# Latent attention: softmax denominator accumulation moved wholly onto GpSimd

A Trainium2 kernel in raw Bass, reviewed for correctness before it was run.

## The reference

~~~python
import math
import jax, jax.numpy as jnp
from jax import lax
import numpy as np
D_MODEL = 1024
BATCH = 1
SEQ = 2048
DEPTH = 2
BLOCK = 128
MLA_HEADS = 6
MLA_Q_RANK = 192
MLA_KV_RANK = 128
MLA_NOPE = 64
MLA_ROPE = 32
MLA_V = 64
DIFF_HEADS = 4
DIFF_QK = 32
DIFF_V = 64
SWA_HEADS = 6
SWA_KV_HEADS = 2
SWA_DIM = 64
WINDOW = 128
W_MLA = MLA_HEADS * MLA_V
W_DIFF = DIFF_HEADS * DIFF_V
W_SWA = SWA_HEADS * SWA_DIM
D_MIX = W_MLA + W_DIFF + W_SWA
IN_SIZES = (MLA_Q_RANK, MLA_KV_RANK, MLA_ROPE,
            DIFF_HEADS * 2 * DIFF_QK, DIFF_HEADS * 2 * DIFF_QK, W_DIFF,
            W_SWA, SWA_KV_HEADS * SWA_DIM, SWA_KV_HEADS * SWA_DIM,
            D_MIX)
D_IN = sum(IN_SIZES)
REL_BUCKETS = 32
REL_MAX_DIST = 128
BIAS_HEADS = DIFF_HEADS + SWA_HEADS
ROPE_THETA = 10000.0
DEEPNORM_ALPHA = (2 * DEPTH) ** 0.25
DEEPNORM_BETA = (8 * DEPTH) ** -0.25
kernel_name = "hymba_style_mla_diff_swa_encoder"
def rms_norm(x, g, eps=1e-6):
    xf = x.astype(jnp.float32)
    y = xf * lax.rsqrt(jnp.mean(xf * xf, axis=-1, keepdims=True) + eps)
    return (y * g.astype(jnp.float32)).astype(x.dtype)
def layer_norm(x, g, b, eps=1e-5):
    xf = x.astype(jnp.float32)
    mu = jnp.mean(xf, axis=-1, keepdims=True)
    var = jnp.mean(jnp.square(xf - mu), axis=-1, keepdims=True)
    y = (xf - mu) * lax.rsqrt(var + eps) * g.astype(jnp.float32) + b.astype(jnp.float32)
    return y.astype(x.dtype)
def t5_bucket(rel):
    half = REL_BUCKETS // 2
    max_exact = half // 2
    ret = jnp.where(rel > 0, half, 0)
    n = jnp.abs(rel)
    nf = jnp.maximum(n, 1).astype(jnp.float32)
    large = max_exact + (jnp.log(nf / max_exact) / math.log(REL_MAX_DIST / max_exact)
                         * (half - max_exact)).astype(jnp.int32)
    large = jnp.minimum(large, half - 1)
    return ret + jnp.where(n < max_exact, n, large)
def rope(x, pos):
    half = x.shape[-1] // 2
    freqs = ROPE_THETA ** (-jnp.arange(half, dtype=jnp.float32) / half)
    ang = pos.astype(jnp.float32)[:, None] * freqs[None, :]
    cos = jnp.cos(ang)[None, :, None, :]
    sin = jnp.sin(ang)[None, :, None, :]
    xf = x.astype(jnp.float32)
    x1, x2 = xf[..., :half], xf[..., half:]
    return jnp.concatenate([x1 * cos - x2 * sin, x2 * cos + x1 * sin], axis=-1).astype(x.dtype)
def to_blocks(t):
    b, s = t.shape[:2]
    return jnp.moveaxis(t.reshape(b, s // BLOCK, BLOCK, *t.shape[2:]), 1, 0)
def from_blocks(t):
    nb, b = t.shape[:2]
    return jnp.moveaxis(t, 0, 1).reshape(b, nb * BLOCK, *t.shape[3:])
def mla_attention(c_q, c_kv, k_rope_in, q_norm, kv_norm, w_uq, w_ukv, pos):
    b, s, _ = c_q.shape
    q = (rms_norm(c_q, q_norm) @ w_uq).reshape(b, s, MLA_HEADS, MLA_NOPE + MLA_ROPE)
    q_nope = q[..., :MLA_NOPE]
    q_rope = rope(q[..., MLA_NOPE:], pos)
    kv = (rms_norm(c_kv, kv_norm) @ w_ukv).reshape(b, s, MLA_HEADS, MLA_NOPE + MLA_V)
    k_nope, v = kv[..., :MLA_NOPE], kv[..., MLA_NOPE:]
    k_rope = rope(k_rope_in[:, :, None, :], pos)[:, :, 0, :]
    scale = 1.0 / math.sqrt(MLA_NOPE + MLA_ROPE)
    def block(args):
        qn, qr = args
        sc = (jnp.einsum('bqhd,bkhd->bhqk', qn, k_nope)
              + jnp.einsum('bqhr,bkr->bhqk', qr, k_rope))
        p = jax.nn.softmax(sc.astype(jnp.float32) * scale, axis=-1)
        return jnp.einsum('bhqk,bkhd->bqhd', p.astype(v.dtype), v)
    o = lax.map(block, (to_blocks(q_nope), to_blocks(q_rope)))
    return from_blocks(o).reshape(b, s, W_MLA)
def diff_attention(q, k, v, lam_vecs, subln, rel_bias, lam_init):
    b, s, _ = q.shape
    nb = s // BLOCK
    q = q.reshape(b, s, DIFF_HEADS, 2, DIFF_QK)
    k = k.reshape(b, s, DIFF_HEADS, 2, DIFF_QK)
    v = v.reshape(b, s, DIFF_HEADS, DIFF_V)
    lv = lam_vecs.astype(jnp.float32)
    lam = jnp.exp(jnp.sum(lv[0] * lv[1])) - jnp.exp(jnp.sum(lv[2] * lv[3])) + lam_init
    table = rel_bias[:, :DIFF_HEADS].T.astype(jnp.float32)
    kpos = jnp.arange(s, dtype=jnp.int32)
    scale = 1.0 / math.sqrt(DIFF_QK)
    def block(args):
        qb, bi = args
        qpos = bi * BLOCK + jnp.arange(BLOCK, dtype=jnp.int32)
        bias = table[:, t5_bucket(kpos[None, :] - qpos[:, None])]
        sc = jnp.einsum('bqhmd,bkhmd->bmhqk', qb, k).astype(jnp.float32) * scale + bias[None, None]
        p = jax.nn.softmax(sc, axis=-1)
        a = p[:, 0] - lam * p[:, 1]
        return jnp.einsum('bhqk,bkhd->bqhd', a.astype(v.dtype), v)
    o = from_blocks(lax.map(block, (to_blocks(q), jnp.arange(nb, dtype=jnp.int32))))
    o = rms_norm(o, subln) * (1.0 - lam_init)
    return o.reshape(b, s, W_DIFF)
def swa_attention(q, k, v, sink, rel_bias):
    b, s, _ = q.shape
    nb = s // BLOCK
    grp = SWA_HEADS // SWA_KV_HEADS
    q = q.reshape(b, nb, BLOCK, SWA_KV_HEADS, grp, SWA_DIM)
    pad = ((0, 0), (BLOCK, BLOCK), (0, 0), (0, 0))
    def windows(t):
        tb = jnp.pad(t.reshape(b, s, SWA_KV_HEADS, SWA_DIM), pad).reshape(
            b, nb + 2, BLOCK, SWA_KV_HEADS, SWA_DIM)
        return jnp.concatenate([tb[:, :-2], tb[:, 1:-1], tb[:, 2:]], axis=2)
    kw, vw = windows(k), windows(v)
    rel = (jnp.arange(3 * BLOCK, dtype=jnp.int32) - BLOCK)[None, :] - jnp.arange(BLOCK, dtype=jnp.int32)[:, None]
    table = rel_bias[:, DIFF_HEADS:].T.astype(jnp.float32)
    bias = table[:, t5_bucket(rel)].reshape(SWA_KV_HEADS, grp, BLOCK, 3 * BLOCK)
    kpos = (jnp.arange(nb, dtype=jnp.int32)[:, None] * BLOCK - BLOCK
            + jnp.arange(3 * BLOCK, dtype=jnp.int32)[None, :])
    mask = (jnp.abs(rel) <= WINDOW)[None] & ((kpos >= 0) & (kpos < s))[:, None, :]
    scale = 1.0 / math.sqrt(SWA_DIM)
    sc = jnp.einsum('bnqgrd,bnkgd->bngrqk', q, kw).astype(jnp.float32) * scale + bias[None, None]
    sc = jnp.where(mask[None, :, None, None], sc, -jnp.inf)
    sink_l = sink.astype(jnp.float32).reshape(SWA_KV_HEADS, grp)[None, None, :, :, None, None]
    m = jnp.maximum(jnp.max(sc, axis=-1, keepdims=True), sink_l)
    p = jnp.exp(sc - m)
    p = p / (jnp.sum(p, axis=-1, keepdims=True) + jnp.exp(sink_l - m))
    o = jnp.einsum('bngrqk,bnkgd->bnqgrd', p.astype(vw.dtype), vw)
    return o.reshape(b, s, W_SWA)
def hybrid_layer(x, w_in, q_norm, kv_norm, w_uq, w_ukv, lam_vecs, subln, sink,
                 rel_bias, w_out, ln_g, ln_b, pos, lam_init):
    h = x @ w_in
    split_points = np.cumsum(IN_SIZES)[:-1].tolist()
    c_q, c_kv, k_r, dq, dk, dv, sq, sk, sv, gate = jnp.split(h, split_points, axis=-1)
    o = jnp.concatenate([
        mla_attention(c_q, c_kv, k_r, q_norm, kv_norm, w_uq, w_ukv, pos),
        diff_attention(dq, dk, dv, lam_vecs, subln, rel_bias, lam_init),
        swa_attention(sq, sk, sv, sink, rel_bias),
    ], axis=-1)
    y = (o * jax.nn.silu(gate)) @ w_out
    return layer_norm(DEEPNORM_ALPHA * x + y, ln_g, ln_b)
def setup_inputs(seed: int = 0) -> dict:
    key = jax.random.key(seed)
    ks = jax.random.split(key, 14)
    f32 = jnp.float32
    nrm = lambda k, shape, sc: jax.random.normal(k, shape, f32) * sc
    return {
        "x": nrm(ks[0], (BATCH, SEQ, D_MODEL), 1.0),
        "w_in": nrm(ks[1], (DEPTH, D_MODEL, D_IN), D_MODEL ** -0.5),
        "mla_q_norm": 1.0 + nrm(ks[2], (DEPTH, MLA_Q_RANK), 0.02),
        "mla_kv_norm": 1.0 + nrm(ks[3], (DEPTH, MLA_KV_RANK), 0.02),
        "mla_w_uq": nrm(ks[4], (DEPTH, MLA_Q_RANK, MLA_HEADS * (MLA_NOPE + MLA_ROPE)), MLA_Q_RANK ** -0.5),
        "mla_w_ukv": nrm(ks[5], (DEPTH, MLA_KV_RANK, MLA_HEADS * (MLA_NOPE + MLA_V)), MLA_KV_RANK ** -0.5),
        "diff_lambda": nrm(ks[6], (DEPTH, 4, DIFF_QK), 0.1),
        "diff_subln": 1.0 + nrm(ks[7], (DEPTH, DIFF_V), 0.02),
        "swa_sink": nrm(ks[8], (DEPTH, SWA_HEADS), 0.5),
        "rel_bias": nrm(ks[9], (REL_BUCKETS, BIAS_HEADS), 0.3),
        "w_out": nrm(ks[10], (DEPTH, D_MIX, D_MODEL), DEEPNORM_BETA * D_MIX ** -0.5),
        "ln_g": 1.0 + nrm(ks[11], (DEPTH, D_MODEL), 0.02),
        "ln_b": nrm(ks[12], (DEPTH, D_MODEL), 0.02),
    }
def reference(x, w_in, mla_q_norm, mla_kv_norm, mla_w_uq, mla_w_ukv, diff_lambda,
              diff_subln, swa_sink, rel_bias, w_out, ln_g, ln_b):
    pos = jnp.arange(x.shape[1], dtype=jnp.int32)
    for l in range(DEPTH):
        lam_init = 0.8 - 0.6 * math.exp(-0.3 * l)
        x = hybrid_layer(x, w_in[l], mla_q_norm[l], mla_kv_norm[l], mla_w_uq[l], mla_w_ukv[l],
                         diff_lambda[l], diff_subln[l], swa_sink[l], rel_bias,
                         w_out[l], ln_g[l], ln_b[l], pos, lam_init)
    return x
_drawn_inputs = setup_inputs
def setup_inputs(seed=0):
    import zlib
    import numpy as np
    out = dict(_drawn_inputs(seed))
    spreads = {}
    factors = {'mla_q_norm': 8.0,
     'mla_kv_norm': 8.0,
     'mla_w_uq': 3.834,
     'mla_w_ukv': 3.647,
     'diff_lambda': 8.0,
     'diff_subln': 8.0,
     'swa_sink': 64.0,
     'rel_bias': 4.791}
    for name, (base, spread) in spreads.items():
        noise = np.random.default_rng([zlib.crc32(name.encode()), seed]).standard_normal(out[name].shape)
        drawn = base * np.exp(spread * noise) if base else spread * noise
        out[name] = __import__('jax').numpy.asarray(drawn.astype(out[name].dtype))
    for name, factor in factors.items():
        out[name] = (out[name] * factor).astype(out[name].dtype)
    return out
~~~

## The kernel before

This version passed the check below.

Parts that the change does not touch are left out, as marked.

~~~python
import math
from contextlib import ExitStack
import numpy as np
import concourse.bass as bass
from concourse import mybir
ALU = mybir.AluOpType
ACT = mybir.ActivationFunctionType
F32 = mybir.dt.float32
F32R = mybir.dt.float32r
AX = mybir.AxisListType
ds = bass.ds
DEPTH = 2
SEQ = 2048
D = 1024
P = 128
KD = D // P
NB = SEQ // P
CH = 512
NCH = SEQ // CH
MLA_HEADS, Q_RANK, KV_RANK, NOPE, ROPE, DV = 6, 192, 128, 64, 32, 64
DIFF_HEADS, DIFF_QK = 4, 32
SWA_HEADS, SWA_KV, SWA_DIM, WINDOW = 6, 2, 64, 128
GRP = SWA_HEADS // SWA_KV
D_MIX = (MLA_HEADS + DIFF_HEADS + SWA_HEADS) * DV
REL_BUCKETS, REL_MAX_DIST = 32, 128
BIAS_HEADS = DIFF_HEADS + SWA_HEADS
ALPHA = float((2 * DEPTH) ** 0.25)
MLA_SCALE = 1.0 / math.sqrt(NOPE + ROPE)
DIFF_SCALE = 1.0 / math.sqrt(DIFF_QK)
SWA_SCALE = 1.0 / math.sqrt(SWA_DIM)
MASKED = -1e30
T_CQ, T_CQ_KR, T_CKV, T_V, T_GATE, T_DQ, T_DK, T_SQ, T_SK = 0, 1, 2, 3, 6, 14, 16, 18, 21
N_RAW, N_SPLIT = 14, 8
N_TILES = N_RAW + N_SPLIT
V_HEADS = MLA_HEADS + DIFF_HEADS + SWA_KV
REL_W = 4 * P - 1
def lam_init(layer):
    return 0.8 - 0.6 * math.exp(-0.3 * layer)
def build(nc, x, w_in, q_norm, kv_norm, w_uq, w_uk, w_uv, lam_vecs, subln, sink, rel_bias,
          w_out, ln_g, ln_b, c_ident, c_rope, c_onehot, c_window, c_sides, c_blocks, c_rows,
          c_pairs, out):
    dram = lambda name, shape: nc.dram_tensor(name, shape, F32).ap()
# ... lines 43 to 55 left out
    with ExitStack() as top:
        ident = top.enter_context(nc.sbuf_tensor("ident", [P, P], F32))
        ident_r = top.enter_context(nc.sbuf_tensor("ident_r", [P, P], F32R))
        ones = top.enter_context(nc.sbuf_tensor("ones", [P, P], F32))
        psum = top.enter_context(nc.psum_tensor("psum", [P, 8, 512], F32))
# ... lines 61 to 74 left out
def stage(shared, name):
# ... lines 76 to 78 left out
    def sem(n):
        used.append(nc.alloc_semaphore(f"{name}_{n}"))
# ... lines 81 to 85 left out
    sb = lambda n, shape, dt=F32: ctx.enter_context(nc.sbuf_tensor(f"{name}_{n}", shape, dt))
    two = lambda n: [sem(f"{n}{b}") for b in range(2)]
    return ctx, sb, sem, two
def bias_tables(shared, rel_bias, c_ident, c_onehot, c_window, c_sides, c_blocks, c_rows,
# ... lines 90 to 92 left out
    with ctx:
# ... lines 94 to 114 left out
        with nc.Block() as block:
# ... lines 116 to 147 left out
            def _(pe):
                pe.wait_ge(spread_ready, 1)
                for h in range(BIAS_HEADS):
                    if h >= 8:
                        pe.wait_ge(rel_ready, h - 7)
                    nc.tensor.matmul(psum[:, h % 8, 0:REL_W], spread[:, h, :], onehot[:, :],
                                     start=True, stop=True).then_inc(rel_psum, 1)
            @block.scalar
            def _(act):
# ... lines 157 to 161 left out
            def _(dve):
# ... lines 163 to 168 left out
                nc.vector.tensor_copy(ident_r[:, :], ident[:, :])
                nc.vector.tensor_copy(blocks_r[:, :], blocks[:, :]).then_inc(side_ready, 1)
                n = 0
                for h in range(DIFF_HEADS):
# ... lines 173 to 175 left out
                    nc.vector.scalar_tensor_tensor(acc[:, :], sides[:, 1, :], far[:, 1, h:h + 1], acc[:, :],
                                                   ALU.mult, ALU.add).then_inc(chain, 1)
                    dve.wait_ge(chain, n + 2)
                    nc.vector.tensor_copy(acc_hi[:, :], acc[:, :]).then_inc(chain, 1)
                    dve.wait_ge(chain, n + 3)
                    nc.vector.tensor_scalar(acc[:, :], acc[:, :], rows[:, 0:1], None, ALU.mult).then_inc(chain, 1)
                    dve.wait_ge(chain, n + 4)
                    nc.vector.scalar_tensor_tensor(side[:, h, :], acc_hi[:, :], rows[:, 1:2], acc[:, :],
                                                   ALU.mult, ALU.add).then_inc(side_ready, 1)
                    dve.wait_ge(side_ready, h + 2)
                    n += 4
# ... lines 187 to 339 left out
def latent_projection(shared, layer, raw_d, q_norm, kv_norm, w_uq, w_uk, w_uv, c_rope,
# ... lines 341 to 343 left out
    QW = MLA_HEADS * (NOPE + 2 * ROPE)
    RANK_B = Q_RANK - P
    NORMS = ((Q_RANK, 1.0 / Q_RANK), (KV_RANK, 1.0 / KV_RANK))
    N_VT = T_GATE - T_V
    TILES = [(t * P, "q") for t in range(6)] + [(t * P, "k") for t in range(3)]
    R1, S1, RS2 = 3, 4, 5
    JOBS = [("kr", None, slice(2 * ROPE, 3 * ROPE))] + [("nope", t, slice(0, P)) for t in range(3)]
    JOBS += [("rot", None, slice(0, P)), ("rot", None, slice(0, 2 * ROPE))] + [("key", 6 + t, slice(0, P)) for t in range(3)]
    DVE_OPS = ["kr_a", "kr_b", "lo0", "lo1", "lo2", "lo3", "a0", "b0", "a1", "b1", "lo4", "lo5", "lo6", "lo7", "lo8"]
    after = {name: n + 1 for n, name in enumerate(DVE_OPS)}
    freed = ["lo1", "lo2", "lo3", "a0", "b0", "b1", "lo6", "lo7", "lo8"]
    with ctx:
# ... lines 356 to 403 left out
        with nc.Block() as block:
# ... lines 405 to 439 left out
            def _(pool):
# ... lines 441 to 460 left out
                for n, (ab, rows) in enumerate((("kr_b", JOBS[0][2]), ("b0", JOBS[4][2]), ("b1", JOBS[5][2]))):
                    pool.wait_ge(dve_done, after[ab])
                    target = rot_a if n != 2 else rot2_a
                    other = rot_b if n != 2 else rot2_b
                    nc.gpsimd.tensor_tensor(target[rows], target[rows], other[rows], ALU.add).then_inc(rotated, 1)
                    pool.wait_ge(rotated, n + 1)
            @block.tensor
# ... lines 468 to 567 left out
            def _(dve):
                for n, (rank, over) in enumerate(NORMS):
                    dve.wait_ge(sums, n + 1)
                    nc.vector.tensor_scalar(means[:, n * NB:(n + 1) * NB], psum[:, 2 + n, 0:NB], over, 1e-6,
                                            ALU.mult, ALU.add).then_inc(means_ready, 1)
                dve.wait_ge(inv_ready, 1)
                def diags(first):
                    for n in range(first, first + NB):
                        if n >= 8 and n % 4 == 0:
# ... lines 577 to 607 left out
                for j in range(4):
                    job_lo(j)
                dve.wait_ge(proj, R1 + 1)
                nc.vector.tensor_tensor(rot_a[:, :], flat(R1), cos[:, :], ALU.mult).then_inc(dve_done, 1)
                dve.wait_ge(proj, S1 + 1)
                nc.vector.tensor_tensor(rot_b[:, :], flat(S1), sin[:, :], ALU.mult).then_inc(dve_done, 1)
                dve.wait_ge(proj, RS2 + 1)
                low, high = JOBS[5][2], slice(2 * ROPE, P)
                dve.wait_ge(v_stored, 16 * N_VT)
                nc.vector.tensor_tensor(rot2_a[low], flat(RS2, low), cos[low, :], ALU.mult).then_inc(dve_done, 1)
                nc.vector.tensor_tensor(rot2_b[low], flat(RS2, high), sin[high, :], ALU.mult).then_inc(dve_done, 1)
                for j in range(4, len(JOBS)):
                    job_lo(j)
def latent_attention(shared, layer, mq_d, mk_d, kr_d, v_d, o_d):
    nc, top, ident, ident_r, ones, psum = shared
    ctx, sb, sem, two = stage(shared, f"mla{layer}")
    K, H = NOPE + ROPE, MLA_HEADS
    HALF = SEQ // 2
    UNITS, STEPS = 2 * H, 2 * H * NB
    QB = HALF // P
    LEAD, LAG, RING = 4, 2, 6
    S0, A0, PV, AUX = 0, 4, 6, 7
    Z_AT, M_AT = 5, NB - LEAD + 1
    DRAIN = Z_AT + 1
    on_pool = [kb for kb in range(NB) if kb % 3 != 2]
    on_dve = [kb for kb in range(NB) if kb % 3 == 2]
    with ctx:
        q_hi = sb("q_hi", [P, 2, SEQ], F32R)
        q_lo = sb("q_lo", [K, 2, SEQ], F32R)
        k_hi = sb("k_hi", [P, 2, SEQ], F32R)
        k_lo = sb("k_lo", [K, 2, SEQ], F32R)
        v_op = sb("v_op", [P, 2, NB, DV])
        probs = sb("probs", [P, RING, HALF])
        sum_pool = sb("sum_pool", [P, 2, HALF])
        sum_dve = sb("sum_dve", [P, 2, HALF])
        o_raw = sb("o_raw", [P, 2, CH])
        o_out = sb("o_out", [P, 2, CH])
        row_max = sb("row_max", [P, 2, QB, 2])
        neg_max = sb("neg_max", [P, 2, QB])
        m_rows = sb("m_rows", [QB, 2, P], F32R)
        a_loaded, s_loaded, v_loaded, m_loaded = two("a_loaded"), two("s_loaded"), two("v_loaded"), two("m_loaded")
        ones_set, swept, maxed, negated, m_turned, m_copied = (
            sem(n) for n in ("ones_set", "swept", "maxed", "negated", "m_turned", "m_copied"))
        scored, exped, pool_added, dve_added, pv_done, pv_copied, z_psum, o_ready = (
            sem(n) for n in ("scored", "exped", "pool_added", "dve_added", "pv_done", "pv_copied", "z_psum", "o_ready"))
        inverted, o_stored = sem("inverted"), two("o_stored")
        def added_with(blocks, per_unit, s):
            return s // NB * per_unit + max(blocks.index(s % NB), 1)
        def sweep_banks(g):
            return A0 if g >= NB else (A0, S0, S0 + 2)[g % 3]
        with nc.Block() as block:
            @block.sync
            def _(sp):
                def load(h):
                    b = h % 2
                    inc = lambda dst, src, s: sp.dma_start(dst.bitcast(F32), src).then_inc(s[b], 16)
                    inc(q_hi[0:K, b, :], mq_d[h, 0], a_loaded)
                    inc(k_hi[0:NOPE, b, :], mk_d[h, 0], a_loaded)
                    inc(k_hi[NOPE:K, b, :], kr_d[0], a_loaded)
                    inc(q_lo[:, b, :], mq_d[h, 1], s_loaded)
                    inc(k_lo[0:NOPE, b, :], mk_d[h, 1], s_loaded)
                    inc(k_lo[NOPE:K, b, :], kr_d[1], s_loaded)
                    sp.dma_start(v_op[:, b].rearrange("p b d -> p (b d)"), v_d[h].rearrange("p b d -> p (b d)")
                                 ).then_inc(v_loaded[b], 16)
                def store(u):
                    h, c = u // 2, u % 2
                    sp.wait_ge(o_ready, u + 1)
                    dst = o_d[h * DV:(h + 1) * DV, c * HALF:(c + 1) * HALF].rearrange("d (a n) -> a d n", n=CH)
                    for a in range(2):
                        sp.dma_start(dst[a], o_out[a * DV:(a + 1) * DV, u % 2, :]).then_inc(o_stored[u % 2], 16)
                load(0)
                load(1)
                for u in range(UNITS):
                    store(u)
                    if u % 2 == 1 and u // 2 + 2 < H:
                        sp.wait_ge(pv_done, (u + 1) * NB)
                        load(u // 2 + 2)
                for b in range(2):
                    sp.wait_ge(o_stored[b], 16 * UNITS)
            @block.tensor
            def _(pe):
# ... lines 689 to 709 left out
                def scores(s):
# ... lines 711 to 719 left out
                            pe.wait_ge(maxed, NB)
                    if s >= 2:
                        pe.wait_ge(exped, s - 1)
                    keys = slice(kb * P, (kb + 1) * P)
                    for m, (k_, q_, rows) in enumerate(((k_hi, q_hi, K + 1), (k_hi, q_lo, K), (k_lo, q_hi, K))):
                        for a in range(2):
                            at = slice(c * HALF + a * CH, c * HALF + (a + 1) * CH)
                            last = nc.tensor.matmul(psum[:, S0 + 2 * (s % 2) + a, :], k_[0:rows, b, keys],
                                                    q_[0:rows, b, at], start=(m == 0), stop=(m == 2))
                    last.then_inc(scored, 1)
                def product(s):
                    u, kb = s // NB, s % NB
                    b = u // 2 % 2
                    if kb == 0:
                        pe.wait_ge(v_loaded[b], 16 * (u // 4 + 1))
                        if u >= 1:
                            pe.wait_ge(pv_copied, u)
                    pe.wait_ge(exped, s + 1)
                    for a in range(2):
                        last = nc.tensor.matmul(psum[a * DV:(a + 1) * DV, PV, :], v_op[:, b, kb, :],
                                                probs[:, s % RING, a * CH:(a + 1) * CH],
                                                start=(kb == 0), stop=(kb == NB - 1))
                    last.then_inc(pv_done, 1)
                def total(u):
                    pe.wait_ge(dve_added, (u + 1) * len(on_dve))
                    if u + 1 < UNITS:
                        pe.wait_ge(m_copied, u + 2)
                    for a in range(2):
                        last = nc.tensor.matmul(psum[a * DV:(a + 1) * DV, AUX, :], ones[:, 0:DV],
                                                sum_dve[:, u % 2, a * CH:(a + 1) * CH], start=True, stop=True)
                    last.then_inc(z_psum, 1)
                for g in range(NB):
                    sweep(g)
                turn_max(0)
                for g in range(NB, NB + LEAD):
                    sweep(g)
                for s in range(STEPS + DRAIN):
                    u, kb = s // NB, s % NB
                    if s < STEPS:
                        scores(s)
                        if kb == M_AT and u + 1 < UNITS:
                            turn_max(u + 1)
                        if s + NB + LEAD < STEPS:
                            sweep(s + NB + LEAD)
                    if LAG <= s < STEPS + LAG:
                        product(s - LAG)
                    if kb == Z_AT and u >= 1:
                        total(u - 1)
            @block.scalar
            def _(act):
                def shift(u):
                    act.wait_ge(m_turned, u + 1)
                    nc.scalar.activation(m_rows[:, u % 2, :], psum[0:QB, AUX, 0:P], ACT.Copy).then_inc(m_copied, 1)
                    act.wait_ge(m_copied, u + 1)
                    h, c = u // 2, u % 2
                    act.dma_start(q_hi[K:K + 1, h % 2, c * HALF:(c + 1) * HALF].bitcast(F32),
                                  m_rows[:, u % 2, :].bitcast(F32)).then_inc(m_loaded[u % 2], 16)
                def raw_out(u):
                    act.wait_ge(pv_done, NB * (u + 1))
                    if u >= 2:
                        act.wait_ge(o_ready, u - 1)
                    nc.scalar.activation(o_raw[:, u % 2, :], psum[:, PV, :], ACT.Copy).then_inc(pv_copied, 1)
                shift(0)
                for s in range(STEPS + LAG + 1):
                    u, kb = s // NB, s % NB
                    if kb == LAG and u >= 1:
                        raw_out(u - 1)
                    if s < STEPS:
                        act.wait_ge(scored, s + 1)
                        if s >= RING:
                            old = s - RING
                            act.wait_ge(pv_done, old + 1)
                            if old % NB in on_pool:
                                act.wait_ge(pool_added, added_with(on_pool, len(on_pool) - 1, old))
                            else:
                                act.wait_ge(dve_added, added_with(on_dve, len(on_dve), old))
                        nc.scalar.activation(probs[:, s % RING, :].rearrange("p (a n) -> p a n", n=CH),
                                             psum[:, S0 + 2 * (s % 2):S0 + 2 * (s % 2) + 2, :], ACT.Exp, scale=MLA_SCALE
                                             ).then_inc(exped, 1)
                    if kb == M_AT and u + 1 < UNITS:
                        shift(u + 1)
            @block.gpsimd
            def _(pool):
                for b in range(2):
                    last = nc.gpsimd.memset(k_hi[K:K + 1, b, :].bitcast(F32), 1.0)
                last.then_inc(ones_set, 1)
                done = 0
                for u in range(UNITS):
                    acc = sum_pool[:, u % 2, :]
                    if u >= 2:
                        pool.wait_ge(dve_added, (u - 1) * len(on_dve))
                    for n, kb in enumerate(on_pool[1:]):
                        s = u * NB + kb
                        pool.wait_ge(exped, s + 1)
                        first = probs[:, (u * NB + on_pool[0]) % RING, :] if n == 0 else acc
                        if n:
                            pool.wait_ge(pool_added, done)
                        nc.gpsimd.tensor_tensor(acc, first, probs[:, s % RING, :], ALU.add).then_inc(pool_added, 1)
                        done += 1
            @block.vector
            def _(dve):
                def maximum(g):
                    u, qb, half = g // NB, g % NB // 2, g % 2
                    dve.wait_ge(swept, g + 1)
                    bank = sweep_banks(g)
                    nc.vector.tensor_reduce(row_max[:, u % 2, qb, half:half + 1], psum[:, bank:bank + 2, :], AX.XY,
                                            ALU.max).then_inc(maxed, 1)
                def negate(u):
                    dve.wait_ge(maxed, NB * (u + 1))
                    if u >= 2:
                        dve.wait_ge(m_turned, u - 1)
                    nc.vector.tensor_reduce(neg_max[:, u % 2, :], row_max[:, u % 2, :, :], AX.X, ALU.max, negate=True
                                            ).then_inc(negated, 1)
                def add(s):
                    u, kb = s // NB, s % NB
                    acc, n = sum_dve[:, u % 2, :], on_dve.index(kb)
                    dve.wait_ge(exped, s + 1)
                    if n == 1 and u >= 2:
                        dve.wait_ge(z_psum, u - 1)
                    if n >= 2:
                        dve.wait_ge(dve_added, u * len(on_dve) + n - 1)
                    if n >= 1:
                        first = probs[:, (u * NB + on_dve[0]) % RING, :] if n == 1 else acc
                        nc.vector.tensor_tensor(acc, first, probs[:, s % RING, :], ALU.add).then_inc(dve_added, 1)
                def join(u):
                    dve.wait_ge(pool_added, (u + 1) * (len(on_pool) - 1))
                    dve.wait_ge(dve_added, (u + 1) * len(on_dve) - 1)
                    nc.vector.tensor_tensor(sum_dve[:, u % 2, :], sum_dve[:, u % 2, :], sum_pool[:, u % 2, :], ALU.add
                                            ).then_inc(dve_added, 1)
                def divide(u):
                    dve.wait_ge(z_psum, u + 1)
                    dve.wait_ge(pv_copied, u + 1)
                    if u >= 2:
                        dve.wait_ge(o_stored[u % 2], 32 * (u // 2))
                    nc.vector.reciprocal(o_out[:, u % 2, :], psum[:, AUX, :]).then_inc(inverted, 1)
                    dve.wait_ge(inverted, u + 1)
                    nc.vector.tensor_tensor(o_out[:, u % 2, :], o_raw[:, u % 2, :], o_out[:, u % 2, :], ALU.mult
                                            ).then_inc(o_ready, 1)
                for g in range(NB):
                    maximum(g)
                negate(0)
                for g in range(NB, NB + LEAD):
                    maximum(g)
                for s in range(STEPS + DRAIN + 2):
                    u, kb = s // NB, s % NB
                    if s < STEPS and kb == M_AT and u + 1 < UNITS:
                        negate(u + 1)
                    if s + NB + LEAD < STEPS:
                        maximum(s + NB + LEAD)
                    if 1 <= s <= STEPS and (s - 1) % NB in on_dve:
                        add(s - 1)
                    if kb == 2 and u >= 1:
                        join(u - 1)
                    if kb == Z_AT + 1 and u >= 1:
                        divide(u - 1)
def full_attention(shared, layer, kind, lam_vecs, mq_d, mk_d, kr_d, split_d, v_d, band_d, side_d,
                   block_d, o_d):
    nc, top, ident, ident_r, ones, psum = shared
    ctx, sb, sem, two = stage(shared, f"{kind}{layer}")
    mla = kind == "mla"
    M = 1 if mla else 2
    HEADS = MLA_HEADS if mla else DIFF_HEADS
    K = NOPE + ROPE if mla else P
    OPS = 2
    SLOTS = 2 if mla else 3
    TURN0, N_TURN = 2 * SLOTS, 6 // SLOTS - 1
    PV0, N_PV = TURN0 + N_TURN, 8 - TURN0 - N_TURN
    DEEP = 2 if mla else 4
    SCALE = MLA_SCALE if mla else DIFF_SCALE
    V0 = 0 if mla else MLA_HEADS
    STEPS = 2 * NB
    GROUPS = STEPS // 2
    PAIRS = HEADS // 2
    HALF = SEQ // 2
    HALVES = 2 * M * STEPS
    CHUNKS = 4 // N_TURN
    DRAIN = 4
    with ctx:
        q_op = sb("q_op", [K, 2, OPS, SEQ], F32R)
        k_op = sb("k_op", [K, 2, OPS, SEQ], F32R)
        v_op = sb("v_op", [P, 2, NB, DV])
        probs = sb("probs", [P, DEEP, SEQ])
        turned = sb("turned", [P, 2, NB, 2 * P])
        o_head = sb("o_head", [DV, 2, SEQ])
# ... lines 904 to 910 left out
        loaded, v_loaded, o_stored = two("loaded"), two("v_loaded"), two("o_stored")
        scored, maxed, shifted, exped, summed, inverted, diag_ready = (
            sem(n) for n in ("scored", "maxed", "shifted", "exped", "summed", "inverted", "diag_ready"))
        turn_done, copied, pv_done, odd_out, total_out, o_ready = (
# ... lines 915 to 923 left out
        LOADS = 16 * (6 if mla else 18)
# ... lines 925 to 932 left out
        def exp_target(n, m):
            return probs[:, n % DEEP, :] if m == 0 else probs1[:, n % 2, :]
        def done_by(first, n, lag):
            return n - lag < STEPS and (n >= lag or not first)
        def group_at(first, n, lag):
            return (n - lag) // 2 if (n - lag) % 2 == 0 and done_by(first, n, lag) else None
        with nc.Block() as block:
            @block.sync
            def _(sp):
# ... lines 942 to 962 left out
                def store(head, b):
                    sp.wait_ge(o_ready, (head + 1) * (NB // 2) + N_PV)
                    row = head * DV + V0 * DV
                    sp.dma_start(o_d[ds(row, DV), :], o_head[:, b, :]).then_inc(o_stored[b], 16)
# ... lines 967 to 984 left out
            def _(pe):
                def scores(i, n, m, half):
# ... lines 987 to 989 left out
                    if qb == 0 and m == 0 and half == 0:
                        pe.wait_ge(loaded[b], i * LOADS + LOADS)
                    pe.wait_ge(exped, i * HALVES + (free + SLOTS))
                    if mla:
                        terms = [(q_op[:, b, x_, at], y_) for x_, y_ in ((0, 0), (0, 1), (1, 0))]
# ... lines 995 to 1001 left out
                    for n_, (c, q, k_, cols) in enumerate(ops):
                        first = all(o[0] != c for o in ops[:n_])
                        final = all(o[0] != c for o in ops[n_ + 1:])
                        last = nc.tensor.matmul(psum[:, 2 * slot + c % 2, cols], q, k_, start=first, stop=final)
                    last.then_inc(scored, 1)
                def turns(i, n, c):
                    if mla:
                        pe.wait_ge(exped, i * HALVES + (2 * n + c // 2 + 1 + SLOTS))
                    else:
                        pe.wait_ge(mixed, i * (2 * STEPS) + (2 * n + c // 2 + 1))
# ... lines 1012 to 1017 left out
                def pv(i, g, chunk):
                    b = g // (NB // 2) % 2
                    bank = PV0 + g % N_PV
                    if chunk == 0:
                        if g % (NB // 2) == 0:
                            pe.wait_ge(v_loaded[b], i * 16 + 16)
                        pe.wait_ge(o_ready, i * GROUPS + (g + 1))
                    pe.wait_ge(copied[chunk % N_TURN],
                               i * (CHUNKS * STEPS) + (CHUNKS * (2 * g + 1) + chunk // N_TURN + 2))
# ... lines 1027 to 1030 left out
                    if chunk == 3:
                        pe.wait_ge(diag_ready, i * STEPS + (2 * g + 2))
                        last = nc.tensor.matmul(psum[0:DV, bank, 2 * P:4 * P], ones[:, 0:DV],
                                                diag[:, g % 2].rearrange("p a n -> p (a n)"), start=True, stop=True)
                        last.then_inc(pv_done, 1)
                def turn_of_mla(i, n, first):
                    if n < STEPS:
                        scores(i, n, 0, 0)
# ... lines 1039 to 1046 left out
                    for lag, chunks in ((3, (0, 1)), (4, (2, 3))):
                        g = group_at(first, n, lag)
                        if g is not None:
                            for chunk in chunks:
                                pv(i, g, chunk)
                def turn_of_diff(i, n, first):
                    early, late = group_at(first, n, 3), group_at(first, n, 4)
                    for m in range(M):
# ... lines 1055 to 1079 left out
            def _(act):
                def exp(i, n, m):
                    act.wait_ge(shifted, i * (M * STEPS) + (M * n + m + 1))
                    for half in range(2):
                        nc.scalar.activation(
                            exp_target(n, m)[:, half * HALF:(half + 1) * HALF].rearrange("p (a n) -> p a n", n=CH),
                            banks(n, m, half), ACT.Exp, bias=shift[:, n % 2, m:m + 1], scale=SCALE,
                            accum_out=row_sum[:, n % 2, m, half:half + 1]).then_inc(exped, 1)
                def copy(i, n, c):
                    dst, src = copy_turned(i, n, c, act)
                    nc.scalar.activation(dst, src, ACT.Copy).then_inc(copied[c % N_TURN], 1)
                def odd_half(i, g):
                    act.wait_ge(pv_done, i * GROUPS + (g + 1))
                    nc.scalar.activation(odd[:, g % 2, :], psum[DV:P, PV0 + g % N_PV, 0:2 * P], ACT.Copy
                                         ).then_inc(odd_out, 1)
                def turn(i, n, first):
                    g = group_at(first, n, 5)
                    if mla:
# ... lines 1098 to 1131 left out
            def _(dve):
                def maximum(i, n, m, half):
                    s = M * n + m
                    dve.wait_ge(scored, i * HALVES + (2 * s + half + 1))
                    nc.vector.tensor_reduce(row_max[:, n % 2, m, half:half + 1], banks(n, m, half), AX.XY, ALU.max
                                            ).then_inc(maxed, 1)
                def to_shift(i, n, m):
                    s = M * n + m
                    dve.wait_ge(maxed, i * HALVES + (2 * s + 2))
                    nc.vector.tensor_scalar(shift[:, n % 2, m:m + 1], row_max[:, n % 2, m, 0:1],
                                            row_max[:, n % 2, m, 1:2], -SCALE, ALU.max, ALU.mult).then_inc(shifted, 1)
                def inverse(i, n):
                    dve.wait_ge(exped, i * HALVES + (2 * M * (n + 1) + SLOTS))
                    nc.vector.tensor_tensor(sums[:, n % 2, 0:M], row_sum[:, n % 2, :, 0], row_sum[:, n % 2, :, 1],
                                            ALU.add).then_inc(summed, 1)
                    dve.wait_ge(summed, i * STEPS + (n + 1))
                    nc.vector.reciprocal(sums[:, n % 2, 2:2 + M], sums[:, n % 2, 0:M]).then_inc(inverted, 1)
# ... lines 1149 to 1163 left out
                def output(i, g):
# ... lines 1165 to 1173 left out
                    nc.vector.tensor_tensor(o_head[:, b, at:at + 2 * P], psum[0:DV, bank, 2 * P:4 * P],
                                            total[:, e, :], ALU.mult
                                            ).then_inc(o_ready, 1)
                dve.sem_inc(o_ready, N_PV)
                for b in range(2):
                    dve.sem_inc(o_stored[b], 16)
                if not mla:
# ... lines 1181 to 1184 left out
                    dve.wait_ge(lam_chain, 2)
                    nc.vector.tensor_reduce(dots[:, 0:2], prod[:, :, :], AX.X, ALU.add).then_inc(dots_ready, 1)
                    dve.wait_ge(dots_exp, 1)
                    nc.vector.tensor_tensor(dots[:, 1:2], dots[:, 3:4], dots[:, 2:3], ALU.subtract).then_inc(lam_chain, 1)
# ... lines 1189 to 1191 left out
                    dve.wait_ge(lam_chain, 4)
                def turn(i, n, first):
                    on, prev, g = n < STEPS, done_by(first, n, 1), group_at(first, n, 5)
                    if on:
# ... lines 1196 to 1229 left out
def window_attention(shared, layer, sink, split_d, v_d, band_f_d, o_d):
# ... lines 1231 to 1235 left out
    LOADS = 16 * 6
    H = SWA_HEADS
    with ctx:
# ... lines 1239 to 1266 left out
        with nc.Block() as block:
            @block.sync
            def _(sp):
# ... lines 1270 to 1288 left out
                for qb in range(NB):
                    sp.wait_ge(o_ready, qb + 1)
                    at = slice(qb * P, (qb + 1) * P)
                    for g in range(SWA_KV):
# ... lines 1293 to 1300 left out
            def _(pe):
                def scores(qb, h):
# ... lines 1303 to 1307 left out
                    if u >= RING:
                        pe.wait_ge(exped, u - RING + 1)
                    dst = psum[:, u % RING, 0:w]
                    nc.tensor.matmul(dst, q_op[:, h, at], k_op[:, h // GRP, keys], start=True, stop=False)
                    nc.tensor.matmul(dst, q_op[:, h, at], k_lo[:, h // GRP, keys], start=False, stop=True
                                     ).then_inc(scored, 1)
                def turns(qb, g):
                    pe.wait_ge(scaled, SWA_KV * qb + g + 1)
# ... lines 1316 to 1323 left out
                def pv(qb):
                    a, z = window(qb)
                    if qb >= 1:
                        pe.wait_ge(o_ready, qb)
                    pe.wait_ge(copied, first_batch[qb + 1])
                    for k in range(a, z):
                        for g in range(SWA_KV):
                            last = nc.tensor.matmul(psum[g * DV:(g + 1) * DV, PV, 0:GRP * P], v_op[:, g, k, :],
                                                    turned[:, qb % 2, g, k - a, :], start=(k == a), stop=(k == z - 1))
                    last.then_inc(pv_done, 1)
                pe.wait_ge(zeroed, 1)
                for n in range(NB + 2):
# ... lines 1336 to 1348 left out
            def _(act):
                def exp(qb, h):
                    u, w = H * qb + h, width(qb) * P
                    act.wait_ge(topped, u + 1)
                    nc.scalar.activation(probs[:, qb % 2, h, 0:w], psum[:, u % RING, 0:w], ACT.Exp,
                                         bias=neg_top[:, qb % 2, h:h + 1], scale=-1.0,
                                         accum_out=row_sum[:, qb % 2, h:h + 1]).then_inc(exped, 1)
                def sink_term(qb):
                    act.wait_ge(gapped, qb + 1)
                    nc.scalar.activation(sink_exp[:, qb % 2, :], sink_gap[:, qb % 2, :], ACT.Exp).then_inc(sink_exped, 1)
                def copies(qb, g):
                    if g == 0 and qb >= 2:
                        act.wait_ge(pv_done, qb - 1)
                    for k in range(width(qb)):
                        n = batch(qb, g, k)
# ... lines 1364 to 1379 left out
            def _(dve):
                def tops(qb, h):
                    u, (a, z) = H * qb + h, window(qb)
                    w, off, e = (z - a) * P, (a - qb + 1) * P, qb % 2
                    dve.wait_ge(scored, u + 1)
                    nc.vector.tensor_tensor_reduce(psum[:, u % RING, 0:w], psum[:, u % RING, 0:w],
                                                   band[:, h, off:off + w], -SWA_SCALE, neg_sinks[:, h:h + 1],
                                                   ALU.add, ALU.min, neg_top[:, e, h:h + 1]).then_inc(topped, 1)
                def gaps(qb):
                    dve.wait_ge(topped, H * (qb + 1))
                    nc.vector.tensor_tensor(sink_gap[:, qb % 2, :], sinks[:, :], neg_top[:, qb % 2, :], ALU.add
                                            ).then_inc(gapped, 1)
                def inverses(qb):
                    e = qb % 2
                    dve.wait_ge(exped, H * (qb + 1))
                    dve.wait_ge(sink_exped, qb + 1)
                    nc.vector.tensor_tensor(denom[:, e, :], row_sum[:, e, :], sink_exp[:, e, :], ALU.add
# ... lines 1397 to 1406 left out
                def output(qb):
                    dve.wait_ge(pv_done, qb + 1)
                    nc.vector.tensor_copy(o_rows[:, :, qb * P:(qb + 1) * P], psum[:, PV, 0:GRP * P].rearrange(
                        "p (h n) -> p h n", n=P)).then_inc(o_ready, 1)
                dve.wait_ge(consts, 32)
                nc.vector.tensor_scalar(neg_sinks[:, :], sinks[:, :], -1.0, None, ALU.mult).then_inc(negated, 1)
# ... lines 1413 to 1430 left out
def output_projection(shared, layer, x, raw_d, o_d, subln, w_out, ln_g, ln_b, c_pairs, dst):
    nc, top, ident, ident_r, ones, psum = shared
    ctx, sb, sem, two = stage(shared, f"out{layer}")
    TB = CH // P
    B0, B1 = MLA_HEADS * DV // P, (MLA_HEADS + DIFF_HEADS) * DV // P
    NT = B1 - B0
    with ctx:
# ... lines 1438 to 1465 left out
        GATED = 4
        sq = sig[:, 0:NT, :]
        with nc.Block() as block:
# ... lines 1469 to 1544 left out
            def _(pool):
# ... lines 1546 to 1554 left out
                for n in range(NB):
# ... lines 1556 to 1561 left out
                    pool.wait_ge(scaled, n + 1)
                    nc.gpsimd.tensor_tensor(res[:, e, :], res[:, e, :], b_row[:, :], ALU.add).then_inc(shifted, 1)
            @block.vector
            def _(dve):
                def gating(c):
# ... lines 1567 to 1575 left out
                    g0 = GATED * c
                    nc.vector.tensor_scalar(sig[:, :, :], sig[:, :, :], 1.0, None, ALU.add).then_inc(gated, 1)
                    dve.wait_ge(gated, g0 + 1)
                    nc.vector.reciprocal(sig[:, :, :], sig[:, :, :]).then_inc(gated, 1)
# ... lines 1580 to 1588 left out
                def norm(n):
# ... lines 1590 to 1595 left out
                    nc.vector.scalar_tensor_tensor(res[:, e, :], x_in[:, e, :], ALPHA,
                                                   psum[:, b:b + 2, :].rearrange("p a n -> p (a n)"),
                                                   ALU.mult, ALU.add).then_inc(summed, 1)
                    dve.wait_ge(summed, n + 1)
                    for f in range(2):
# ... lines 1601 to 1627 left out
def constants():
# ... lines 1629 to 1640 left out
    return {
        "c_ident": np.eye(P, dtype=f32),
        "c_rope": np.stack([np.tile(cos, (2 * P // ROPE, 1)), np.tile(np.concatenate([-sin, sin]), (P // ROPE, 1))]),
        "c_onehot": onehot,
        "c_window": np.where(np.abs(rel) <= WINDOW, 0.0, MASKED).astype(f32),
        "c_sides": np.stack([np.tile(left, (2, 1)), np.tile(right, (2, 1))], 1).astype(f32),
        "c_blocks": np.tile(kb == qb, (2, 1)).astype(f32),
# ... lines 1648 to 1657 left out
def kernel(**inputs):
# ... lines 1659 to 1686 left out
    ins = [nc.dram_tensor(f"in_{k}", v.shape, mybir.dt.from_np(v.dtype), kind="ExternalInput").ap()
           for k, v in arrays.items()]
    out = nc.dram_tensor("out", (SEQ, D), F32, kind="ExternalOutput").ap()
# ... lines 1690 to 1693 left out
~~~

## The change

The change gives the running sum of the exponentiated scores in `latent_attention` to GpSimd alone, instead of splitting key blocks between GpSimd and VectorE and joining the two halves. `sum_dve`, `dve_added`, `add` and `join` disappear. TensorE's `total` now multiplies the ones matrix by `sum_pool` directly, and as far as the adds go the probability ring is released on one counter, `pool_added`. This frees VectorE for the row-maximum sweep and the final division, and saves one SBUF buffer.

~~~diff
--- before.py
+++ after.py
@@ -628,32 +628,29 @@
     LEAD, LAG, RING = 4, 2, 6
     S0, A0, PV, AUX = 0, 4, 6, 7
     Z_AT, M_AT = 5, NB - LEAD + 1
     DRAIN = Z_AT + 1
-    on_pool = [kb for kb in range(NB) if kb % 3 != 2]
-    on_dve = [kb for kb in range(NB) if kb % 3 == 2]
     with ctx:
         q_hi = sb("q_hi", [P, 2, SEQ], F32R)
         q_lo = sb("q_lo", [K, 2, SEQ], F32R)
         k_hi = sb("k_hi", [P, 2, SEQ], F32R)
         k_lo = sb("k_lo", [K, 2, SEQ], F32R)
         v_op = sb("v_op", [P, 2, NB, DV])
         probs = sb("probs", [P, RING, HALF])
         sum_pool = sb("sum_pool", [P, 2, HALF])
-        sum_dve = sb("sum_dve", [P, 2, HALF])
         o_raw = sb("o_raw", [P, 2, CH])
         o_out = sb("o_out", [P, 2, CH])
         row_max = sb("row_max", [P, 2, QB, 2])
         neg_max = sb("neg_max", [P, 2, QB])
         m_rows = sb("m_rows", [QB, 2, P], F32R)
         a_loaded, s_loaded, v_loaded, m_loaded = two("a_loaded"), two("s_loaded"), two("v_loaded"), two("m_loaded")
         ones_set, swept, maxed, negated, m_turned, m_copied = (
             sem(n) for n in ("ones_set", "swept", "maxed", "negated", "m_turned", "m_copied"))
-        scored, exped, pool_added, dve_added, pv_done, pv_copied, z_psum, o_ready = (
-            sem(n) for n in ("scored", "exped", "pool_added", "dve_added", "pv_done", "pv_copied", "z_psum", "o_ready"))
+        scored, exped, pool_added, pv_done, pv_copied, z_psum, o_ready = (
+            sem(n) for n in ("scored", "exped", "pool_added", "pv_done", "pv_copied", "z_psum", "o_ready"))
         inverted, o_stored = sem("inverted"), two("o_stored")
-        def added_with(blocks, per_unit, s):
-            return s // NB * per_unit + max(blocks.index(s % NB), 1)
+        def added_with(s):
+            return s // NB * (NB - 1) + max(s % NB, 1)
         def sweep_banks(g):
             return A0 if g >= NB else (A0, S0, S0 + 2)[g % 3]
         with nc.Block() as block:
             @block.sync
@@ -740,14 +737,14 @@
                                                 probs[:, s % RING, a * CH:(a + 1) * CH],
                                                 start=(kb == 0), stop=(kb == NB - 1))
                     last.then_inc(pv_done, 1)
                 def total(u):
-                    pe.wait_ge(dve_added, (u + 1) * len(on_dve))
+                    pe.wait_ge(pool_added, (u + 1) * (NB - 1))
                     if u + 1 < UNITS:
                         pe.wait_ge(m_copied, u + 2)
                     for a in range(2):
                         last = nc.tensor.matmul(psum[a * DV:(a + 1) * DV, AUX, :], ones[:, 0:DV],
-                                                sum_dve[:, u % 2, a * CH:(a + 1) * CH], start=True, stop=True)
+                                                sum_pool[:, u % 2, a * CH:(a + 1) * CH], start=True, stop=True)
                     last.then_inc(z_psum, 1)
                 for g in range(NB):
                     sweep(g)
                 turn_max(0)
@@ -788,12 +785,9 @@
                         act.wait_ge(scored, s + 1)
                         if s >= RING:
                             old = s - RING
                             act.wait_ge(pv_done, old + 1)
-                            if old % NB in on_pool:
-                                act.wait_ge(pool_added, added_with(on_pool, len(on_pool) - 1, old))
-                            else:
-                                act.wait_ge(dve_added, added_with(on_dve, len(on_dve), old))
+                            act.wait_ge(pool_added, added_with(old))
                         nc.scalar.activation(probs[:, s % RING, :].rearrange("p (a n) -> p a n", n=CH),
                                              psum[:, S0 + 2 * (s % 2):S0 + 2 * (s % 2) + 2, :], ACT.Exp, scale=MLA_SCALE
                                              ).then_inc(exped, 1)
                     if kb == M_AT and u + 1 < UNITS:
@@ -806,13 +800,13 @@
                 done = 0
                 for u in range(UNITS):
                     acc = sum_pool[:, u % 2, :]
                     if u >= 2:
-                        pool.wait_ge(dve_added, (u - 1) * len(on_dve))
-                    for n, kb in enumerate(on_pool[1:]):
+                        pool.wait_ge(z_psum, u - 1)
+                    for n, kb in enumerate(range(1, NB)):
                         s = u * NB + kb
                         pool.wait_ge(exped, s + 1)
-                        first = probs[:, (u * NB + on_pool[0]) % RING, :] if n == 0 else acc
+                        first = probs[:, u * NB % RING, :] if n == 0 else acc
                         if n:
                             pool.wait_ge(pool_added, done)
                         nc.gpsimd.tensor_tensor(acc, first, probs[:, s % RING, :], ALU.add).then_inc(pool_added, 1)
                         done += 1
@@ -829,24 +823,8 @@
                     if u >= 2:
                         dve.wait_ge(m_turned, u - 1)
                     nc.vector.tensor_reduce(neg_max[:, u % 2, :], row_max[:, u % 2, :, :], AX.X, ALU.max, negate=True
                                             ).then_inc(negated, 1)
-                def add(s):
-                    u, kb = s // NB, s % NB
-                    acc, n = sum_dve[:, u % 2, :], on_dve.index(kb)
-                    dve.wait_ge(exped, s + 1)
-                    if n == 1 and u >= 2:
-                        dve.wait_ge(z_psum, u - 1)
-                    if n >= 2:
-                        dve.wait_ge(dve_added, u * len(on_dve) + n - 1)
-                    if n >= 1:
-                        first = probs[:, (u * NB + on_dve[0]) % RING, :] if n == 1 else acc
-                        nc.vector.tensor_tensor(acc, first, probs[:, s % RING, :], ALU.add).then_inc(dve_added, 1)
-                def join(u):
-                    dve.wait_ge(pool_added, (u + 1) * (len(on_pool) - 1))
-                    dve.wait_ge(dve_added, (u + 1) * len(on_dve) - 1)
-                    nc.vector.tensor_tensor(sum_dve[:, u % 2, :], sum_dve[:, u % 2, :], sum_pool[:, u % 2, :], ALU.add
-                                            ).then_inc(dve_added, 1)
                 def divide(u):
                     dve.wait_ge(z_psum, u + 1)
                     dve.wait_ge(pv_copied, u + 1)
                     if u >= 2:
@@ -865,12 +843,8 @@
                     if s < STEPS and kb == M_AT and u + 1 < UNITS:
                         negate(u + 1)
                     if s + NB + LEAD < STEPS:
                         maximum(s + NB + LEAD)
-                    if 1 <= s <= STEPS and (s - 1) % NB in on_dve:
-                        add(s - 1)
-                    if kb == 2 and u >= 1:
-                        join(u - 1)
                     if kb == Z_AT + 1 and u >= 1:
                         divide(u - 1)
 def full_attention(shared, layer, kind, lam_vecs, mq_d, mk_d, kr_d, split_d, v_d, band_d, side_d,
                    block_d, o_d):
~~~

## The check

The check is the build for the chip, then a run in the instruction-level simulator with its race detector on. The run must end, and the outputs must be finite and agree with the reference within bounds. The ways it can end:

A. it passes
B. a data race: two accesses to the same memory (SBUF, PSUM or DRAM) that nothing orders, a PSUM bank conflict among them
C. a semaphore race: a wait that different increments can meet, or an increment or clear that is not ordered with a wait and can change what the wait sees
D. deadlock or hang: instructions wait on each other for ever, whether the build finds the cycle, the simulator stops, or the run times out
E. NaN or inf turns up in an output or on the way
F. wrong values: finite, but they differ from the reference by more than the check allows
G. a read of memory that was never written or still holds another tile's data, or an access out of bounds
H. the build refuses the kernel: no space, an operand or instruction that the hardware rules do not allow, or a check of the builder such as low-precision accumulation
I. the chip stops the program with an error

## The review, before the run

Constants: NB = 16, UNITS = 12, STEPS = 192, RING = 6, Z_AT = 5, M_AT = 13, LEAD = 4.

**`pool_added` counts.** Each unit makes 15 adds, and the k-th add consumes block k; the first also consumes block 0. `added_with(s)` returns `s // NB * (NB - 1) + max(s % NB, 1)`. Blocks 0 and 1 therefore need 15u+1 and block k needs 15u+k, which is right. `total(u)` waits for 15(u+1), the unit's last add. Only GpSimd increments this semaphore. Safe.

**`probs` ring.** ACT writes slot s%6 after `pv_done >= old + 1` and `pool_added >= added_with(old)`, so both readers are covered. The first add reads `u * NB % RING` and waits for `exped >= 16u+2`, so both operands exist. Safe.

**`sum_pool`.** GpSimd rewrites buffer u%2 after `pool.wait_ge(z_psum, u - 1)`, which is `total(u-2)`, its only reader on another engine. Adds within a unit wait on `pool_added >= done`. Safe.

**Deadlock.** `total(u-1)` runs at PE step 16u+5 and needs exps only up to 16u-1. GpSimd's unit u needs `total(u-2)`, a full unit earlier. Exp s needs the add of s-6, whose inputs are exps no later than s-5. The DVE loop of 200 steps reaches `divide(11)` at 198, PE reaches `total(11)` at 197, and ACT reaches `raw_out(11)` at 194. No cycle was found.

**`row_max`, `neg_max`, `o_raw`, `o_out`.** Their orders run through `swept`, `maxed`, `negated`, `m_turned`, `pv_copied`, `inverted`, `o_ready` and `o_stored`. The removed DVE operations did not carry them.

**PSUM bank AUX.** Three things use it: `turn_max` (PE write, ACT read), `total` (PE write), and `divide` (DVE read through `nc.vector.reciprocal(o_out[:, u % 2, :], psum[:, AUX, :])`). A new `total(u)` must come after the reciprocal of `divide(u-1)`.

For u ≤ 10, `pe.wait_ge(m_copied, u + 2)` implies `shift(u+1)`, hence `turn_max(u+1)`, which consumes `negate(u+1)`. DVE issues that negate at step 16u+13. This is after `divide(u-1)` at 16u+6, where `dve.wait_ge(inverted, u + 1)` has already confirmed the reciprocal. The order holds.

For u = 11 the guard `if u + 1 < UNITS` skips that wait, leaving only `pool_added >= 180`. Before the change the wait was `dve_added >= 60`. Its last increment came from `join(11)` at DVE step 194, after `divide(10)` at 182 and its `inverted` wait, so the old wait also carried the release of AUX.

Other routes by which PE could learn that `divide(10)` has read AUX:
- The last sweep is at PE step 171, so `maxed` carries DVE only to that point. The last `negate` is at step 173. Both precede 182.
- `product` for unit 11 waits for `pv_copied >= 11`. `raw_out(10)` waits only for `o_ready >= 9`, which is `divide(8)`.
- `raw_out(11)` needs only `o_ready >= 10`, and `total(11)` does not wait for it anyway.
- GpSimd's unit 11 waits on `z_psum >= 10` and on `exped`. Neither carries `divide(10)`.
- `o_ready` 11 reaches only the sync engine's store, and no later load follows it.
- The omitted lines of `sweep`, `turn_max` and `scores` make their last calls at steps 171, 173−16+16 = 173 and 191. Only a DVE wait inside the late `scores` could help, and nothing there needs one.

PE's write of AUX in `total(11)` is therefore unordered with DVE's read of the same bank in `divide(10)`. About sixteen steps separate them in practice, so the values would probably survive. A detector that works from semaphore order should still report the pair. The Trainium skill's PSUM page says that engines sharing a bank and quadrant must be guarded by a semaphore because the hardware does not arbitrate.

**Numerics and shapes.** It is the same fp32 sum in another order, with the same [128, 1024] operands. GpSimd touches only SBUF. SBUF use falls.

The place that deserves the least trust is `total` for the last unit.

A 0.22, B 0.70, C 0.02, D 0.02, E 0.005, F 0.015, G 0.005, H 0.01, I 0.005

Forecast: B

## The result

The version failed with a data race.

~~~text
PsumBankConflict: PSUM bank conflict (core 0): PE WRITE(psum) and the earlier DVE READ(psum) both use PSUM bank 7, partitions 0-31, and nothing orders them: the earlier instruction is DVE instruction #358 and engine PE is only synchronized with DVE instructions through #357. Two engines may not access one 2048-byte PSUM bank within the same 32-partition quadrant at the same time, reads included and whether or not their bytes overlap (here partitions 0-127 on DVE and 0-63 on PE): the bank is one single-ported RAM per partition and the hardware does not arbitrate. On trn2 the NEFF runs to completion and NRT reports TRAINIUM_NC_ERROR_TYPE_PSUM_COLLISION (NRT_EXEC_COMPLETED_WITH_ERR, code 1004), a colliding read can return corrupted data and a colliding Activation or DVE write is mostly dropped; measured for every pairing of a PE write, an Activation read or write and a DVE read or write in one block, clean across quadrants and across banks. Order the two with a semaphore wait, or put them on different banks. (neuron-cc's scheduler fences such pairs, in a pass concourse does not run; Tile serializes the accesses to each PSUM bank.)
Prior Instruction I-6171 : DVE Reciprocal wait:S[mla0_o_stored0]>=160 out=[dt.float32@mla0_o_out_set:[[1024, 128], [1, 512]]] in=[dt.float32@psum_set+3584:[[4096, 128], [1, 512]]]  update:S[mla0_inverted]++1
Current Instruction I-4306 :  PE Matmult wait:S[mla0_pool_added]>=180 out=[dt.float32@psum_set+3584:[[4096, 64], [1, 512]]] in=[dt.float32@mla0_sum_pool_set+1024:[[2048, 128], [1, 512]], dt.float32@ones_set:[[128, 128], [1, 64]]] start_tensor_calc=True stop_tensor_calc=True tile_size=(128, 64) tile_position=(0, 0) 
~~~

## The repair

A later version passed the same check. Against the failing version:

~~~diff
--- before.py
+++ after.py
@@ -733,18 +733,20 @@
                             pe.wait_ge(pv_copied, u)
                     pe.wait_ge(exped, s + 1)
                     for a in range(2):
                         last = nc.tensor.matmul(psum[a * DV:(a + 1) * DV, PV, :], v_op[:, b, kb, :],
                                                 probs[:, s % RING, a * CH:(a + 1) * CH],
                                                 start=(kb == 0), stop=(kb == NB - 1))
                     last.then_inc(pv_done, 1)
                 def total(u):
                     pe.wait_ge(pool_added, (u + 1) * (NB - 1))
+                    if u >= 1:
+                        pe.wait_ge(inverted, u)
                     if u + 1 < UNITS:
                         pe.wait_ge(m_copied, u + 2)
                     for a in range(2):
                         last = nc.tensor.matmul(psum[a * DV:(a + 1) * DV, AUX, :], ones[:, 0:DV],
                                                 sum_pool[:, u % 2, a * CH:(a + 1) * CH], start=True, stop=True)
                     last.then_inc(z_psum, 1)
                 for g in range(NB):
                     sweep(g)
                 turn_max(0)
~~~

## Why

**The fault.** `total` takes its release from a different engine than before, and that release no longer carries the order for PSUM bank AUX (bank 7). The lines are `pe.wait_ge(pool_added, (u + 1) * (NB - 1))` and, below it, the guard `if u + 1 < UNITS:` over the `m_copied` wait.

Bank 7 serves every unit. `total(u)` writes the denominators there. `divide(u)` reads them with `nc.vector.reciprocal(o_out[:, u % 2, :], psum[:, AUX, :])`. There is one bank for all units, so `total(u)` must come after the reciprocal of `divide(u-1)`.

**Which trips the message names.**
- The PE Matmult waits for `pool_added` 180. Each unit has 15 adds, so 180 = 12 · 15 and this is `total(11)`, the last unit.
- The DVE Reciprocal waits for `mla0_o_stored0` at 160. The code waits for `32 * (u // 2)` with `u % 2` equal to 0, so `u // 2` is 5 and this is `divide(10)`.
- The write's offset in `sum_pool` is 1024, which is buffer 1 and agrees with u = 11.

**Why earlier units pass.** For u up to 10, PE also waits for `m_copied >= u + 2`. That implies `shift(u+1)`, which waits on `m_turned`, and so `turn_max(u+1)`. The body of `turn_max` is not printed; its consuming `negate(u+1)` follows from the semaphores' names and uses. DVE issues `negate(u+1)` at its step 16u+13, after `divide(u-1)` at step 16u+6, and that `divide` has passed its own `dve.wait_ge(inverted, u + 1)`, which for it means `inverted >= u`. The release of AUX is therefore a by-product of the row-maximum chain.

**Why the last unit fails.** For u = 11 no next maximum exists, so the guard skips the wait. Only `pool_added >= 180` remains. GpSimd reaches it from `exped`, `z_psum >= 10` (that is, `total(9)`) and its own adds, none of which depend on `divide(10)`. DVE's last maximum is at step 171 and its last `negate` at 173, both before `divide(10)` at 182. This agrees with the message that PE knows DVE only up to the instruction just before the reciprocal.

Before the change the wait was `dve_added >= 60`. Its last increment was `join(11)`, at DVE step 194, after `divide(10)` and its `inverted` wait. Deleting `join` removed that implicit edge.

**The repair.** The line that matters is `pe.wait_ge(inverted, u)`. `divide` raises `inverted` once per unit on the reciprocal itself, so u increments mean that `divide(u-1)` has finished reading bank 7. For `total(11)` this is `inverted >= 11`, exactly the missing edge.

It cures the fault, because PE now really waits for the read to complete. It adds no cycle: `divide(u-1)` needs `total(u-1)`, not `total(u)`. The later version passed, and these two lines are the whole difference.

The guard `if u >= 1:` only skips the first unit, where there is no earlier read. For units 1 to 10 the new wait repeats what the `m_copied` chain already gives. Limiting it to the last unit should be enough (not run).

**What the evidence does not settle.** The numbers #357 and #358 cannot be counted out, since earlier stages are partly unprinted. The run stopped at this conflict, so it does not itself show whether the values would have been right. The calls per layer are not printed; if layer 1 runs the same code, it has the same gap, but the failing run did not reach it.

## On a chip

The hazard is real on a chip, but timing decides whether it strikes. If DVE were late enough that `divide(10)` overlapped `total(11)`, the Trainium skill's PSUM page says that the hardware does not arbitrate, the run ends with error 1004 and the colliding read can return wrong data; if it were later still, unit 10 would be divided by unit 11's sums. By the code, about sixteen steps lie between the two, so most runs would probably be clean; no chip run is shown.

## The review in hindsight

The review forecast B and named the pair that the tool reported: the write of AUX in `total(11)` against the reciprocal of `divide(10)`.

The deciding step was to ask what each wait proves besides its own buffer, and then to evaluate the guard at its last trip. "For u = 11 the guard `if u + 1 < UNITS` skips that wait, leaving only `pool_added >= 180`" isolates the one trip without cover. Comparing it with the old `dve_added >= 60`, whose last increment came from `join(11)`, showed that the deletion and not the new counting had broken the order. The list of other routes, with step numbers or semaphore counts, then closed the ways of escape that the printed code shows.

One weak point: on the late `scores` it says "nothing there needs one". Part of that function is left out, so this was an estimate; the message that PE is not synchronized with the reciprocal bears it out. The earlier remark that the removed DVE operations did not carry the orders of the four SBUF buffers it lists is borne out by the later version, which passed with the wait for bank AUX as its one addition.

## What to carry to other kernels

When work moves to another engine, list everything the old semaphore wait proved by program order on the old engine, including the release of banks that the moved work never touches. Check a shared PSUM bank for an edge between any two accesses from different engines, here from its last reader to its next writer, and evaluate every guard such as `if u + 1 < UNITS` at the first and last trip. A wait on the reader's own completion, as on `inverted` here, states the order directly and does not rest on neighbouring work that a later change may remove.
